# A change to a kernel

A Trainium2 kernel in raw Bass. Each change is traced through the code before it is run; then its result is given, and at the end why.

## The inputs

From the reference program:

~~~python
D_MODEL = 1024
BATCH = 1
SEQ = 512
DEPTH = 2
D_ATTN = 512
ATTN_HEADS = 4
ATTN_QK_DIM = 64
ATTN_V_DIM = 128
Q_BLOCK = 128
REL_BUCKETS = 32
REL_MAX_DISTANCE = 128
SUBLN_EPS = 1e-5
D_HYENA = 512
HYENA_ORDER = 2
HYENA_SHORT_CONV = 3
N_DIRS = 2
FILTER_BANDS = 16
FILTER_EMB = 2 * FILTER_BANDS + 1
FILTER_WIDTH = 64
FAST_DECAY_PCT = 0.3
SLOW_DECAY_PCT = 1.5
DECAY_TARGET = 1e-2
NORM_EPS = 1e-6
FILTER_CH = N_DIRS * HYENA_ORDER * D_HYENA
W_IN_COLS = 4 * D_ATTN + 4 * D_HYENA + 2 * D_MODEL
GDN_HEADS = 4
GDN_DK = 128
GDN_DV = 128
GDN_CHUNK = 64
CONV_K = 4
MLA_HEADS = 8
MLA_Q_LORA = 384
MLA_KV_LORA = 256
MLA_NOPE = 128
MLA_ROPE = 64
MLA_DV = 128
ROPE_THETA = 10000.0
LRU_WIDTH = 512
LRU_BLOCKS = 8
LRU_BW = LRU_WIDTH // LRU_BLOCKS
RG_C = 8.0
RMS_EPS = 1e-6
L2_EPS = 1e-6
GDN_WIDTH = GDN_HEADS * GDN_DV
MLA_WIDTH = MLA_HEADS * MLA_DV
MIX_WIDTH = GDN_WIDTH + MLA_WIDTH + LRU_WIDTH
MLA_QK = MLA_NOPE + MLA_ROPE
IN_WIDTH = sum(IN_SPLITS)
def setup_inputs(seed=0):
    out = dict(first_inputs(seed))
    for name, value in second_inputs(seed + 1).items():
        if name != "x":
            out[name + "_2"] = value
    return out
def setup_inputs(seed=0):
    import zlib
    import numpy as np
    out = dict(_drawn_inputs(seed))
    spreads = {}
    factors = {'conv_b': 6.359,
     'flt_b1': 3.507,
     'flt_b2': 2.712,
     'flt_freq': 8.0,
     'norm_gain_2': 8.0,
     'gdn_out_norm_2': 8.0,
     'mla_q_norm_2': 8.0,
     'mla_kv_norm_2': 8.0,
     'lru_conv_b_2': 4.9,
     'lru_b_r_2': 27.911,
     'lru_b_i_2': 8.0,
     'final_norm_2': 26.775}
    for name, (base, spread) in spreads.items():
        noise = np.random.default_rng([zlib.crc32(name.encode()), seed]).standard_normal(out[name].shape)
        drawn = base * np.exp(spread * noise) if base else spread * noise
        out[name] = __import__('jax').numpy.asarray(drawn.astype(out[name].dtype))
    for name, factor in factors.items():
        out[name] = (out[name] * factor).astype(out[name].dtype)
    return out
~~~

## The kernel

This version passes the check below. Parts that the changes do not touch are left out, as marked.

~~~python
import math
from contextlib import ExitStack
import numpy as np
import concourse.bass as bass
from concourse import mybir
ALU = mybir.AluOpType
ACT = mybir.ActivationFunctionType
AX = mybir.AxisListType
F32 = mybir.dt.float32
F32R = mybir.dt.float32r
P = 128
S = 512
D = 1024
KT = D // P
NT = S // P
DEPTH = 2
# ... lines 17 to 30 left out
MH = 8
# ... lines 32 to 44 left out
SPLIT = ("u", "q", "k", "v", "za", "zh", "gh", "ga", "lx", "gc", "gba", "lz", "mq", "mkv", "gz", "mz",
         "wo", "wo2")
PARTS = {"A0": 0, "M0": 1, "A1": 2, "M1": 3, "B0": 4, "V0": 5, "B1": 6, "V1": 7}
def columns(parts):
    at, n = {}, 0
    for name, k in parts:
        at[name] = n
        n += k
    return at, n
# ... lines 54 to 62 left out
    (0, "ut"): [("q", 0)], (0, "us"): [("q", j) for j in range(1, 4)] + [("k", j) for j in range(4)] + [("v", 0)],
    (0, "iy"): [("v", 1)], (1, "ut"): [("v", 2)],
    (1, "us"): [("v", 3)] + [("za", j) for j in range(4)] + [("zh", 0), ("zh", 1)],
}
BESIDE_ATTENTION = [[("gh", n)] if n < KT else [("ph", n - KT)] for n in range(H * NT)]
BESIDE_LATENT = [[] for _ in range(MH * NT)]
for _h in range(1, MH):
    BESIDE_LATENT[NT * _h] = [("mz", _h - 1)]
# ... lines 71 to 76 stand in the diff
        return [(kind, l, o, n) for n in range(8)]
    for l in range(DEPTH):
        jobs += [("ss", f"A{l}")] if l else []
        for j in range(12):
            jobs += [("mlp", l, j // 2)] if j in (0, 2, 4) else []
            jobs += [("u", l, j)]
            turn, tbs = FILTERS_AFTER.get(j, (0, ()))
            jobs += [("flt", l, turn, tb, d) for tb in tbs for d in range(DIRS)]
# ... lines 85 to 92 left out
        todo = [(h, i) for h in range(H) for i in range(NT)]
        for n, (h, i) in enumerate(todo):
            if n == 0:
                jobs += [("s", l, h, i, 0), ("s", l, h, i, 1)]
            if n + 1 < len(todo):
                jobs += [("s", l, *todo[n + 1], 0), ("s", l, *todo[n + 1], 1)]
            jobs += [(g, l, j) for g, j in BESIDE_ATTENTION[n]]
            jobs += [("wt", l, h, i)] + ([("o", l, h - 1)] if i == 0 and h else [])
        jobs += [("ga", l, 0), ("o", l, H - 1)]
# ... lines 102 to 110 stand in the diff
        jobs += [("lb", l, j) for j in range(8)] + [("gN", l)]
        jobs += [("gB", l, h, r) for h in range(H) for r in (1, 0)] + [("mkv", l, j) for j in range(3)]
        jobs += [(g, l, tt) for tt in range(NT) for g in ("kk", "qk")] + [(g, l, tt) for g in ("kN", "vN")
                                                                          for tt in range(NT)]
        jobs += [("qs", l), ("ks", l)] + [("X0", l, tt) for tt in range(NT)]
        for n in range(1, len(LEVELS)):
            jobs += ([("qr", l, n - 3)] if n >= 3 else []) + [("P", l, n, tt) for tt in range(NT)]
            jobs += [(g, l, n, tt) for tt in range(NT) for g in (("dXT", "dX") if n < len(LEVELS) - 1 else ("dXT",))]
        jobs += [("qr", l, 3)] + [(g, l, tt) for tt in range(NT) for g in ("w", "u_")]
        for ck in range(NC_):
            jobs += [("vn", l, ck), ("qn", l, ck)] + ([("su", l, ck)] if ck < NC_ - 1 else []) + [("oc", l, ck)]
        jobs += [("kn", l, h) for h in range(MH)] + [("on", l)]
        jobs += [("vv", l, h) for h in range(MH)] + [("nb", l, h) for h in range(H)]
        todo = [(h, i) for h in range(MH) for i in range(NT)]
        for n, (h, i) in enumerate(todo):
            jobs += ([("ms", l, h, i), ("ms", l, *todo[1])] if n == 0 else [])
            jobs += ([("ms", l, *todo[n + 2])] if n + 2 < len(todo) else [])
# ... lines 128 to 135 stand in the diff
    for job in psum_plan():
        g, l, n = job[0], job[1], job[-1]
        if g in SPLIT:
            split.append(job)
        if g == "wo2":
            direct.append((job, job))
        elif g in per and n % per[g] == 0:
            direct.append((job, (g, l, n + per[g] - 1)))
    return split, direct
def load_order():
    at = {job: n for n, job in enumerate(psum_plan())}
    split, direct = weight_chunks()
    todo = [(-9, "layer", 0), (-7, "transforms", 0), (-6, "bias rows", 0)]
    todo += [(at[split[n - 4]] + 0.1 if n >= 4 else -10 if n < 2 else -8, "split", n) for n in range(len(split))]
    for n in range(len(direct)):
        todo.append((-5 if n < 2 else at[direct[n - 2][1]] + 0.2, "direct", n))
    for l in range(DEPTH):
# ... lines 153 to 162 stand in the diff
STEPS = {
    "ones": (), "relb": (H,), "sq": (5, KT), "h": (5, KT), "h_hi": (8, KT), "h_lo": (8, KT // 2), "h_lo_odd": (8, KT // 2),
    "post": (DEPTH, KT), "x": (DEPTH, KT // 2), "x_odd": (DEPTH, KT // 2),
    "lam_sums": (DEPTH, 2), "lam_exp": (DEPTH,), "uc_mid": (DEPTH, 12),
    "lmax": (DEPTH, H, NT, 2), "exp": (DEPTH, H, NT, 2), "w": (DEPTH, H, NT), "o_sq": (DEPTH, H), "ya": (DEPTH, H),
    "mlp_arg": (DEPTH, 3), "mlp_sb": (DEPTH, 3), "decay": (DEPTH, ORDERS, 4), "pq1": (DEPTH, ORDERS, 4),
    "hg": (DEPTH, ORDERS), "yeo": (DEPTH, ORDERS, 4), "z_out": (DEPTH, ORDERS, 4), "zh_used": (DEPTH, 4),
    "ga_sig": (DEPTH, 2), "gh_sig": (DEPTH, 2), "gated": (DEPTH, KT), "post_sq": (DEPTH, KT),
# ... lines 171 to 177 left out
    "mmax": (DEPTH, MH, NT), "mp": (DEPTH, MH, NT), "mixed": (DEPTH, 12),
}
def program(nc, t):
    ctx = ExitStack()
    with ctx:
# ... lines 183 to 195 left out
        ones = sb("ones", [P, P])
# ... lines 197 to 209 left out
        def region(plan):
            at, n = {}, 0
            for name, size in plan:
                at[name] = n
                n += size
            assert n <= ARENA, n
            return at
        def view(at, name, *shape):
            n = int(np.prod(shape))
            a = arena[:, at[name]:at[name] + n]
# ... lines 220 to 223 left out
        HYENA = 16640
# ... lines 225 to 250 left out
        def tiles8(at):
            return arena[:, at:at + KT * S].rearrange("p (k s) -> p k s", k=KT)
        rb = region([("oa", 2048), ("oc", 2048), ("mq", 1536), ("mkv", 1024), ("kr", 512), ("v", 2048), ("lt", 2048),
                     ("kbe", 2048), ("XT", 2048), ("X", 2048), ("q", 2048), ("k", 2048), ("qg", 2048), ("at", 2048),
# ... lines 255 to 261 left out
        dtm, ltm = view(rb, "at", 4, H, P), view(rb, "lt", 4, H, P)
# ... lines 263 to 274 left out
        qn, kn = view({"qn": rb["lt"]}, "qn", MH, S), view({"kn": rb["XT"]}, "kn", MH, S)
        vn, PT = view({"vn": rb["q"]}, "vn", MH, S), view({"PT": rb["qg"]}, "PT", 2, 4, S)
        ob, pm = view({"ob": rb["Pm"]}, "ob", MH, S), view(rb, "spare", 3, S)
        zm, zg = qn, kn
        xs = {"A0": tiles8(HYENA), "A1": tiles8(HYENA), "B0": tiles8(HYENA), "B1": tiles8(rb["q"]), "F": tiles8(rb["q"])}
        hs = {"A0": tiles8(HYENA + KT * S), "B1": tiles8(rb["q"] + KT * S)}
        hs.update({"A1": hs["A0"], "B0": hs["A0"], "F": hs["B1"]})
        lu, lr, li, la, lbb = (view(rb, n, 4, S) for n in ("lt", "XT", "X", "qg", "at"))
# ... lines 283 to 299 left out
        PLACE = {job: (n % 8, n // 8 + 1) for n, job in enumerate(psum_plan())}
# ... lines 301 to 312 left out
        SPLIT_AT = {job: n for n, job in enumerate(split)}
        DIRECT_AT = {first: n for n, (first, last) in enumerate(direct)}
# ... lines 315 to 326 left out
        def after(name, *index):
            return steps[name], count(name, *index)
        def bank(*job):
            return banks[PLACE[job][0]]
        def filled(*job):
            return bank_full[PLACE[job][0]]
# ... lines 333 to 340 left out
        def _(sp):
            for half in range(2):
                k = slice(4 * half, 4 * half + 4)
                sp.dma_start(xs["A0"][:, k, :], t["xT"].rearrange("(k p) s -> p k s", p=P)[:, k, :]).then_inc(x_first[half], 16)
            for dst, src in ((con[:, :], t["con"]),
                             (colA[:, :, :], t["colA"]), (colB[:, :, :], t["colB"]), (sel[:, :], t["sel"]), (heads4[:, :, :], t["heads4"])):
                sp.dma_start(dst, src).then_inc(const_in, 16)
            for kind, n in load_order():
# ... lines 349 to 357 left out
                elif kind == "layer":
# ... lines 359 to 362 left out
                    for dst, src in ((mlpw[0:EMB, 0, :], t["w1"][n]), (mlpw[:, 1, :], t["w2"][n]),
                                     (mlpw[:, 2, :], t["w3"][n]), (mlpc[:, :], t["mlpc"][n]),
                                     (lamv[:, :, :], t["lamv"][n].partition_broadcast(P))):
                        sp.dma_start(dst, src).then_inc(layer_in, 16)
# ... lines 367 to 391 left out
                elif kind == "gate blocks":
                    sp.wait_ge(*(full("mo", n - 1, MH - 1) if n else full("ps", DEPTH - 1)))
                    sp.dma_start(lw[:, :, :, :], t["lru_w"][n]).then_inc(lru_in, 16)
                elif kind == "x in":
                    l = int(n[1])
                    if n[0] == "A":
                        sp.wait_ge(*after("ya", l, H - 1))
                    else:
                        sp.wait_ge(*full("mo", l, MH - 1))
                    if n == "A0":
                        sp.dma_start(xs["A1"], t["xT"].rearrange("(k p) s -> p k s", p=P)).then_inc(x_in, 16)
                    else:
                        sp.wait_ge(x_out, 16 * NORMS[n])
                        sp.dma_start(xs["B1"] if n[0] == "B" else xs[n], t["x_park"]).then_inc(x_in, 16)
                elif kind == "x out":
                    l = int(n[1])
                    if n[0] == "A":
                        sp.wait_ge(*after("x", l, KT // 2 - 1))
                        sp.wait_ge(*after("x_odd", l, KT // 2 - 1))
                    else:
                        sp.wait_ge(*read("wo2", l, KT - 1))
                    sp.dma_start(t["x_park"], xs["A1"] if n[0] == "A" else xs["B1"]).then_inc(x_out, 16)
            for k in range(0, KT, 2):
                sp.wait_ge(*after("h", "F", k + 1))
                sp.dma_start(t["out"].rearrange("(k p) s -> p k s", p=P)[:, k:k + 2, :],
                             hs["F"][:, k:k + 2, :]).then_inc(out_done, 16)
            sp.wait_ge(out_done, 16 * KT // 2)
        @block.tensor
        def _(pe):
            mm = nc.tensor.matmul
            order = iter(psum_plan())
            def take(*job):
                assert next(order) == job, job
                n, turn = PLACE[job]
                if turn > 1:
                    pe.wait_ge(bank_read[n], turn - 1)
                return banks[n]
            def direct_w(first, kt):
                n = DIRECT_AT[first]
                pe.wait_ge(direct_in[n % 2], 16 * (n // 2 + 1))
                return wdir[:, n % 2, :].rearrange("p (j k n) -> p j k n", k=kt, n=P) if kt in (2, 4, 8) \
                    else wdir[:, n % 2, 0:2 * kt * P].rearrange("p (j k n) -> p j k n", k=kt, n=P)
            def split_tile(*job, parts=None, ps=None):
                n = SPLIT_AT[job]
                wd = width(job)
                hi, lo = (part[:, n % 2, 0:KT * wd].rearrange("p (k n) -> p k n", k=KT) for part in (w_hi, w_lo))
                begun = ps is not None
                if not begun:
                    ps = take(*job)
                pe.wait_ge(hi_done, n + 1)
                for k in range(KT):
                    if parts:
                        pe.wait_ge(*after("h_hi", PARTS[parts], k))
                    mm(ps[0:wd, 0:S], hi[:, k, :].bitcast(F32R), h_hi[:, k, :].bitcast(F32R), start=k == 0 and not begun,
                       stop=False)
                if parts:
                    pe.wait_ge(lo_done, n + 1)
                    for k in range(KT):
                        mm(ps[0:wd, 0:S], lo[:, k, :].bitcast(F32R), h_hi[:, k, :].bitcast(F32R), start=False, stop=False)
                for k in range(KT):
                    if parts:
                        pe.wait_ge(*after("h_lo_odd" if k % 2 else "h_lo", PARTS[parts], k // 2))
                    ins = mm(ps[0:wd, 0:S], hi[:, k, :].bitcast(F32R), h_lo[:, k, :].bitcast(F32R), start=False,
                             stop=bool(parts) and k == KT - 1)
                if not parts:
                    pe.wait_ge(lo_done, n + 1)
                    for k in range(KT):
                        ins = mm(ps[0:wd, 0:S], lo[:, k, :].bitcast(F32R), h_hi[:, k, :].bitcast(F32R), start=False,
                                 stop=k == KT - 1)
                ins.then_inc(filled(*job), 1)
            def column_sums(job, tiles):
                ps = take(*job)
                for n, (src, wait) in enumerate(tiles):
# ... lines 465 to 470 stand in the diff
            pe.wait_ge(bias_in, 32)
            for h in range(H):
                for half in range(2):
                    job = ("bias", h, half)
                    ps = take(*job)
                    pe.wait_ge(*after("relb", h))
                    mm(ps[:, :], relw[:, h, :], onehot[:, half * 512:half * 512 + 512], start=True, stop=True).then_inc(filled(*job), 1)
            for l in range(DEPTH):
                ph = f"A{l}"
                if l:
                    column_sums(("ss", ph), [(hs[ph][:, k, :], ("sq", ph, k)) for k in range(KT)])
                def network(n):
                    ps = take("mlp", l, n)
                    if n == 0:
                        pe.wait_ge(layer_in, 16 * 5 * (l + 1))
                        pe.wait_ge(ztab_in, 16 * (l + 1))
                        mm(ps[0:FW, 0:S], mlpw[0:EMB, 0, :], ztab, start=True, stop=True).then_inc(filled("mlp", l, n), 1)
                    else:
                        pe.wait_ge(*after("mlp_sb", l, n - 1))
                        mm(ps[0:FW, 0:S], mlpw[:, n, :], aT[0:FW, :], start=True, stop=True).then_inc(filled("mlp", l, n), 1)
                def filters(o, tb):
                    for d in range(DIRS):
                        ps = take("flt", l, o, tb, d)
                        mm(ps[:, 0:512], aT[0:FW, tb:S:RES],
                           fwo[:, d, :], start=True, stop=True).then_inc(filled("flt", l, o, tb, d), 1)
                def tile(g, j):
                    if g in SPLIT:
                        split_tile(g, l, j)
                        return
                    per, kt, src = {"pa": (2, 4, za), "ph": (2, 4, uc)}[g]
                    ps = take(g, l, j)
                    w = direct_w((g, l, j - j % per), kt)
                    for k in range(kt):
                        ins = mm(ps[:, 0:S], w[:, j % per, k, :], src[:, k, :], start=k == 0, stop=k == kt - 1)
                    ins.then_inc(filled(g, l, j), 1)
                def filter_spectrum(o):
# ... lines 507 to 509 left out
                    for n, sums in enumerate(FS_SUMS):
                        ps = take("fs", l, o, n)
                        for k, (m, pm_, r) in enumerate(sums):
                            ins = mm(ps[:, 0:512], dft[:, m, :], pq[:, pm_, r, :], start=k == 0, stop=k == len(sums) - 1)
                        ins.then_inc(filled("fs", l, o, n), 1)
                def signal_spectrum(o):
                    for n, (part, r) in enumerate(US_SUMS):
                        ps = take("us", l, o, n)
                        mm(ps[:, 0:512], dft[:, 4 * part + r, :], uN[:, r, :], start=True,
                           stop=True).then_inc(filled("us", l, o, n), 1)
                network(0)
                for j in range(12):
                    if j in (2, 4):
                        network(j // 2)
                    split_tile("u", l, j, parts=None if j else ph)
# ... lines 525 to 533 left out
                for o in range(ORDERS):
# ... lines 535 to 539 left out
                    for tb in range(4):
                        ps = take("ut", l, o, tb)
                        for ct in range(4):
                            ins = nc.tensor.transpose(ps[:, ct * P:(ct + 1) * P], uc[:, ct, tb:S:RES], ident)
                        ins.then_inc(filled("ut", l, o, tb), 1)
# ... lines 545 to 552 left out
                    out = [take("iy", l, o, ct) for ct in range(4)]
                    for r in (0, 2, 1, 3):
                        pe.wait_ge(*after("yeo", l, o, (0, 2, 1, 3).index(r)))
                        for ct in range(4):
                            for part in range(2):
                                ins = mm(out[ct][:, r * P:(r + 1) * P], YEO[:, r, part, ct * P:(ct + 1) * P],
                                         idft[:, r, part, :], start=part == 0, stop=part == 1)
                            if r == RES - 1:
                                ins.then_inc(filled("iy", l, o, ct), 1)
# ... lines 562 to 564 left out
                for h in range(H):
                    ps = take("vt", l, h)
# ... lines 567 to 569 left out
                    ins.then_inc(filled("vt", l, h), 1)
                for j in range(2, 4):
                    tile("zh", j)
                def scores(h, i):
                    for cc in range(2):
                        ps = take("s", l, h, i, cc)
                        mm(ps[:, 0:S], qA[64 * cc:64 * cc + 64, h, i * P:(i + 1) * P],
                                    kA[64 * cc:64 * cc + 64, h, :], start=True, stop=True).then_inc(filled("s", l, h, i, cc), 1)
                def turn_w(h, i):
                    ps = take("wt", l, h, i)
# ... lines 580 to 582 left out
                    ins.then_inc(filled("wt", l, h, i), 1)
                def values(h):
                    ps = take("o", l, h)
                    pe.wait_ge(*read("wt", l, h, NT - 1))
                    for kb in range(NT):
                        ins = mm(ps[:, 0:S], vA[:, h, kb * P:(kb + 1) * P], WT[:, h % 2, kb, :],
                                 start=kb == 0, stop=kb == NT - 1)
                    ins.then_inc(filled("o", l, h), 1)
# ... lines 591 to 593 left out
                for n, (h, i) in enumerate(todo):
# ... lines 595 to 603 left out
                tile("ga", 0)
                values(H - 1)
                for h in range(H):
                    for j in BEFORE_HEAD_NORM[h]:
                        tile("ga", j)
                    column_sums(("os", l, h), [(tmp[:, h % 2, :], ("o_sq", l, h))])
                for j in BEFORE_HEAD_NORM[H]:
                    tile("ga", j)
# ... lines 612 to 623 stand in the diff
                        return
                    per, kt, src = {"qn": (2, 3, cq), "qr": (2, 3, cq), "kn": (4, 2, ckv)}[g]
                    ps = take(g, l, j)
                    w = direct_w((g, l, j - j % per), kt)
                    for k in range(kt):
                        ins = mm(ps[:, 0:S], w[:, j % per, k, :], src[:, k, :], start=k == 0, stop=k == kt - 1)
                    ins.then_inc(filled(g, l, j), 1)
                def row_sums(job, srcs, waits):
                    ps = take(*job)
                    for n, src in enumerate(srcs):
                        pe.wait_ge(*after(*waits[n]))
                        ins = mm(ps[0:H, 0:S], onecol[:, H - 1 - n:2 * H - 1 - n], src, start=n == 0, stop=n == H - 1)
                    ins.then_inc(filled(*job), 1)
                for j in range(4):
                    split_tile("lx", l, j, parts=None if j else ph)
                for j in range(4):
                    tile("gc", j)
                pe.wait_ge(lru_in, 16 * (l + 1))
                for j in range(4):
                    for gate in range(2):
                        ps = take("lg", l, j, gate)
                        pe.wait_ge(*read("lx", l, j))
                        for b in range(2):
                            ins = mm(ps[64 * b:64 * b + 64, 0:S], lw[64 * b:64 * b + 64, gate, j, 0:64],
                                     lu[64 * b:64 * b + 64, j, :], start=True, stop=True)
                        ins.then_inc(filled("lg", l, j, gate), 1)
                for j in range(4, 8):
                    tile("gc", j)
                tile("gba")
                for j in range(8, 12):
                    tile("gc", j)
# ... lines 655 to 661 left out
                for j in range(8):
                    ps = take("lb", l, j)
                    if j % 4 == 0:
                        pe.wait_ge(*after("l2_inv", l, j // 4))
                    mm(ps[:, 0:S], sel[:, (j % 4) * P:(j % 4 + 1) * P], (row_q, row_k)[j // 4],
                       start=True, stop=True).then_inc(filled("lb", l, j), 1)
                ps = take("gN", l)
# ... lines 669 to 674 left out
                ins.then_inc(filled("gN", l), 1)
                for h in range(H):
                    for r in (1, 0):
                        ps = take("gB", l, h, r)
                        mm(ps[:, 0:S], sel[:, h * P:(h + 1) * P], gates[:, r, :], start=True, stop=True).then_inc(filled("gB", l, h, r), 1)
# ... lines 680 to 683 left out
                for tt in range(NT):
                    for kind, other in (("kk", kB), ("qk", qB)):
                        ps = take(kind, l, tt)
                        for h in range(H):
                            ins = mm(ps[:, h * P:(h + 1) * P], kB[:, h, tt * P:(tt + 1) * P],
                                     other[:, h, tt * P:(tt + 1) * P], start=True, stop=True)
                        ins.then_inc(filled(kind, l, tt), 1)
                for kind, src in (("kN", kB), ("vN", vB)):
                    for tt in range(NT):
                        ps = take(kind, l, tt)
                        for h in range(H):
                            ins = nc.tensor.transpose(ps[:, h * P:(h + 1) * P], src[:, h, tt * P:(tt + 1) * P], ident)
                        ins.then_inc(filled(kind, l, tt), 1)
                column_sums(("qs", l), [(cqs[:, j, :], ("cq_sq", l, j)) for j in range(3)])
                column_sums(("ks", l), [(cqs[:, j, :], ("cq_sq", l, 3 + j)) for j in range(2)])
                for tt in range(NT):
                    ps = take("X0", l, tt)
# ... lines 701 to 703 left out
                    ins.then_inc(filled("X0", l, tt), 1)
                for n in range(1, len(LEVELS)):
# ... lines 706 to 709 left out
                    for tt in range(NT):
                        ps = take("P", l, n, tt)
                        pe.wait_ge(*(after("Mt", l, tt) if n == 1 else after("Mt_next", l, n - 2, tt)))
                        pe.wait_ge(*(read("dX", l, n - 1, tt) if n > 1 else read("X0", l, tt)))
                        for h in range(H):
                            ins = mm(ps[:, h * P:(h + 1) * P], Mt[:, tt, h, :], X[:, tt, h, :], start=True, stop=True)
                        ins.then_inc(filled("P", l, n, tt), 1)
                    for tt in range(NT):
                        pe.wait_ge(*read("P", l, n, tt))
                        pe.wait_ge(*(read("dXT", l, n - 1, tt) if n > 1 else after("XT0", l, tt)))
                        ps = take("dXT", l, n, tt)
                        for h in range(H):
                            ins = mm(ps[:, h * P:(h + 1) * P], Pm[:, tt, h, :], XT[:, tt, h, :], start=True, stop=True)
                        ins.then_inc(filled("dXT", l, n, tt), 1)
                        if n < len(LEVELS) - 1:
                            ps = take("dX", l, n, tt)
                            for h in range(H):
                                ins = mm(ps[:, h * P:(h + 1) * P], XT[:, tt, h, :], Pm[:, tt, h, :],
                                         start=True, stop=True)
                            ins.then_inc(filled("dX", l, n, tt), 1)
# ... lines 730 to 732 left out
                for tt in range(NT):
                    pe.wait_ge(*read("dXT", l, len(LEVELS) - 1, tt))
                    ps = take("w", l, tt)
                    for h in range(H):
                        ins = mm(ps[:, h * P:(h + 1) * P], kbe[:, tt, h, :], XT[:, tt, h, :], start=True, stop=True)
                    ins.then_inc(filled("w", l, tt), 1)
                    ps = take("u_", l, tt)
                    for h in range(H):
                        ins = mm(ps[:, h * P:(h + 1) * P], XT[:, tt, h, :], vb[:, tt, h, :], start=True, stop=True)
                    ins.then_inc(filled("u_", l, tt), 1)
# ... lines 743 to 745 left out
                for ck in range(NC_):
# ... lines 747 to 749 left out
                    ps = take("vn", l, ck)
                    for h in range(H):
                        ins = mm(ps[part, h * P:(h + 1) * P], wT[:, tt, h, part], st[:, ck % 2, h, :],
                                 start=True, stop=True)
                    ins.then_inc(filled("vn", l, ck), 1)
                    tile("qn", ck)
                    pe.wait_ge(*read("vn", l, ck))
                    if ck < NC_ - 1:
                        ps = take("su", l, ck)
                        for h in range(H):
                            ins = mm(ps[:, h * P:(h + 1) * P], kg[part, tt, h, :], vnew[part, tt % 2, h, :],
                                     start=True, stop=True)
                        ins.then_inc(filled("su", l, ck), 1)
                    ps = take("oc", l, ck)
                    for h in range(H):
                        mm(ps[:, h * CH:(h + 1) * CH], st[:, ck % 2, h, :], qg[:, h, ck * CH:(ck + 1) * CH],
                           start=True, stop=False)
                        ins = mm(ps[:, h * CH:(h + 1) * CH], vnew[part, tt % 2, h, :], dtm[part, tt, h, part],
                                 start=False, stop=True)
                    ins.then_inc(filled("oc", l, ck), 1)
                pe.wait_ge(*after("ckv_norm", l, 1))
                for h in range(MH):
                    tile("kn", h)
                row_sums(("on", l), [onsq[:, h, :] for h in range(H)], [("on_sq", l, h) for h in range(H)])
                for h in range(MH):
                    ps = take("vv", l, h)
                    w = direct_w(("vv", l, h - h % 4), 2)
                    for tt in range(NT):
                        for k in range(2):
                            ins = mm(ps[:, tt * P:(tt + 1) * P], ckv[:, k, tt * P:(tt + 1) * P], w[:, h % 4, k, :],
                                     start=k == 0, stop=k == 1)
                    ins.then_inc(filled("vv", l, h), 1)
                for h in range(H):
                    ps = take("nb", l, h)
                    if h == 0:
                        pe.wait_ge(*after("on_inv", l))
                    mm(ps[:, 0:S], sel[:, h * P:(h + 1) * P], row_q, start=True, stop=True).then_inc(filled("nb", l, h), 1)
                def mscores(h, i):
                    n = (i + 1) * P
                    off = ROPE * (h % 2)
                    ps = take("ms", l, h, i)
                    mm(ps[:, 0:n], qn[:, h, i * P:(i + 1) * P], kn[:, h, 0:n], start=True, stop=False)
                    mm(ps[:, 0:n], qr[off:off + ROPE, h // 2, i * P:(i + 1) * P], kr[off:off + ROPE, 0:n],
                                start=False, stop=True).then_inc(filled("ms", l, h, i), 1)
                def mturn(h, i):
                    ps = take("mt", l, h, i)
# ... lines 796 to 798 left out
                    ins.then_inc(filled("mt", l, h, i), 1)
                def mvalues(h):
                    ps = take("mo", l, h)
                    pe.wait_ge(*read("mt", l, h, NT - 1))
                    for kb in range(NT):
                        ins = mm(ps[:, kb * P:S], vn[:, h, kb * P:(kb + 1) * P], PT[:, h % 2, kb, kb * P:S],
                                 start=kb == 0, stop=kb == NT - 1)
                    ins.then_inc(filled("mo", l, h), 1)
                todo = [(h, i) for h in range(MH) for i in range(NT)]
                pe.wait_ge(*read("vv", l, MH - 1))
                mscores(*todo[0])
                mscores(*todo[1])
                for n, (h, i) in enumerate(todo):
                    if n + 2 < len(todo):
                        mscores(*todo[n + 2])
                    for g, j in BESIDE_LATENT[n]:
                        tile(g, j)
                    mturn(h, i)
                    if i == 0 and h:
                        mvalues(h - 1)
                mvalues(MH - 1)
# ... lines 820 to 834 stand in the diff
            steps_done = [0]
            def link(ins):
                steps_done[0] += 1
                ins.then_inc(act_step, 1)
                act.wait_ge(act_step, steps_done[0])
            act.dma_start(onehot, t["onehot"]).then_inc(bias_in, 16)
            act.dma_start(relb[:, :], t["rel_bias"]).then_inc(bias_in, 16)
            def split_weights(n):
# ... lines 843 to 849 left out
            def parts_hi(ph, src, wait):
                for k in range(KT):
                    act.wait_ge(*wait(k))
                    a(h_hi[:, k, :].bitcast(F32R), src[:, k, :], ACT.Copy).then_inc(up("h_hi", PARTS[ph], k), 1)
            def squares(ph, x_done):
                for k in range(KT):
                    if ph in ("B1", "F"):
                        await_split("wo2", NORMS[ph] - 3, k)
                    act.wait_ge(*x_done(k))
                    a(hs[ph][:, k, :], xs[ph][:, k, :], ACT.Square).then_inc(up("sq", ph, k), 1)
                    act.wait_ge(*after("sq", ph, k))
# ... lines 861 to 864 left out
            act.wait_ge(*after("ones"))
            squares("A0", lambda k: (x_first[k // 4], 16))
            root(("ss", "A0"), D, EPS6)
# ... lines 868 to 873 left out
            for l in range(DEPTH):
                ph = f"A{l}"
                ca = lambda name, n=0: colA[:, l, COL_A[name] + n:COL_A[name] + n + 1]
                if l:
                    squares(ph, lambda k: after("x_odd" if k % 2 else "x", l - 1, k // 2))
                    root(("ss", ph), D, EPS6)
                parts_hi(ph, hs[ph], lambda k: after("h", ph, k))
# ... lines 881 to 929 left out
                def signal_twos(o):
                    act.wait_ge(*after("hg", l, 1))
                    for n, (part, r) in enumerate(US_SUMS):
# ... lines 933 to 995 left out
                for n, (h, i) in enumerate(todo):
# ... lines 997 to 1010 left out
                for h in range(H):
                    for sq in ((0, 1), (2,), (3,), ())[h]:
                        if sq >= 2:
                            act.wait_ge(*full("os", l, sq - 2))
                        a(tmp[:, sq % 2, :], oA[:, sq, :], ACT.Square).then_inc(up("o_sq", l, sq), 1)
                        act.wait_ge(*after("o_sq", l, sq))
# ... lines 1017 to 1026 left out
                parts_hi(f"M{l}", PA, lambda k: after("gated", l, k))
                for j in range(KT):
                    await_split("wo", l, j)
                    a(PH[:, j, :], bank("wo", l, j)[:, 0:S], ACT.Copy).then_inc(release("wo", l, j), 1)
                    act.wait_ge(*read("wo", l, j))
                    a(hs["A0"][:, j, :], PH[:, j, :], ACT.Square).then_inc(up("post_sq", l, j), 1)
                root(("ps", l), D, EPS6)
            for l in range(DEPTH):
                ph = f"B{l}"
                cb = lambda name, n=0: colB[:, l, COL_B[name] + n:COL_B[name] + n + 1]
                squares(ph, lambda k: read("wo2", l - 1, k) if l else
                        after("x_odd" if k % 2 else "x", DEPTH - 1, k // 2))
                root(("ss", ph), D, EPS6)
                parts_hi(ph, hs[ph], lambda k: after("h", ph, k))
# ... lines 1041 to 1047 left out
                def conv_mid(j):
                    await_split("gc", l, j)
                    a(gqkv(j), bank("gc", l, j)[:, 0:S], ACT.Identity, scale=cb("gw", 36 + j),
# ... lines 1051 to 1064 left out
                for j in range(4):
                    await_split("lx", l, j)
                    a(lu[:, j, :], bank("lx", l, j)[:, 0:S], ACT.Identity, scale=cb("lw", 12 + j),
# ... lines 1068 to 1073 left out
                for j in range(4):
                    for gate, dst, bcol in ((0, lr, "br"), (1, li, "bi")):
                        act.wait_ge(*full("lg", l, j, gate))
                        a(dst[:, j, :], bank("lg", l, j, gate)[:, 0:S], ACT.Sigmoid, bias=cb(bcol, j)).then_inc(release("lg", l, j, gate), 1)
# ... lines 1078 to 1102 left out
                for j in range(12):
                    act.wait_ge(*read("gc", l, j))
# ... lines 1105 to 1136 left out
                for j in range(5):
                    if j == 3:
                        act.wait_ge(*full("qs", l))
                    src = cq[:, j, :] if j < 3 else ckv[:, j - 3, :]
                    a(cqs[:, j % 3, :], src, ACT.Square).then_inc(up("cq_sq", l, j), 1)
# ... lines 1142 to 1177 left out
                for h in range(MH):
                    keep(("kn", l, h), kn[:, h, :])
                row_root(("on", l), row_q, P)
                for h in range(MH):
                    keep(("vv", l, h), vn[:, h, :])
                act.wait_ge(*after("qr_sb", l, 3))
                todo = [(h, i) for h in range(MH) for i in range(NT)]
# ... lines 1185 to 1192 left out
                def mkeep(h, i):
                    act.wait_ge(*full("mt", l, h, i))
                    if i == 0 and h >= 2:
                        act.wait_ge(*full("mo", l, h - 2))
# ... lines 1197 to 1199 left out
                def keep_values(h):
                    act.wait_ge(*full("mo", l, h))
                    a(ob[:, h, :], bank("mo", l, h)[:, 0:S], ACT.Copy).then_inc(release("mo", l, h), 1)
                mexps(*todo[0])
                mexps(*todo[1])
                for n, (h, i) in enumerate(todo):
                    if n + 2 < len(todo):
                        mexps(*todo[n + 2])
                    for g, j in BESIDE_LATENT[n]:
                        keep((g, l, j), (zm if g == "mz" else zg)[:, j, :])
# ... lines 1210 to 1215 left out
                keep_values(MH - 1)
                keep(("mz", l, MH - 1), zm[:, MH - 1, :])
                a(zm[:, 4:8, :], zm[:, 4:8, :], ACT.Silu).then_inc(up("z_silu", l, 2), 1)
                parts_hi(f"V{l}", ob, lambda k: after("mixed", l, 4 + k))
            squares("F", lambda k: read("wo2", DEPTH - 1, k))
            root(("ss", "F"), D, EPS6)
        @block.vector
        def _(dve):
# ... lines 1224 to 1229 left out
            link(v.memset(ones[:, :], 1.0))
            link(v.memset(onecol[:, :], 0.0))
            link(v.memset(onecol[:, H - 1:H], 1.0))
            for n, val in enumerate((1e-6, 1e-5, 0.0, 1.0, 1.0)):
                link(v.memset(small[:, n:n + 1], val))
            v.memset(relw[:, :, :], 0.0).then_inc(up("ones",), 1)
            dve.wait_ge(*after("ones",))
# ... lines 1237 to 1243 left out
            def lo_odd(ph, src):
                for k in range(1, KT, 2):
                    dve.wait_ge(*after("h_hi", PARTS[ph], k))
                    v.tensor_tensor(h_lo[:, k, :].bitcast(F32R), src[:, k, :], h_hi[:, k, :],
                                    ALU.subtract).then_inc(up("h_lo_odd", PARTS[ph], k // 2), 1)
            def norm_in(ph, gain):
                dve.wait_ge(*read("ss", ph))
                recip()
                for k in range(KT):
                    v.scalar_tensor_tensor(hs[ph][:, k, :], xs[ph][:, k, :], gain(k), rs[:, :], ALU.mult, ALU.mult).then_inc(up("h", ph, k), 1)
                if ph != "F":
                    lo_odd(ph, hs[ph])
            for l in range(DEPTH):
                ph = f"A{l}"
# ... lines 1258 to 1414 left out
                for n, (h, i) in enumerate(todo):
# ... lines 1416 to 1422 left out
                        v.tensor_tensor(PH[:, j, :], bank("ph", l, j)[:, 0:S], PH[:, j, :], ALU.mult).then_inc(release("ph", l, j), 1)
# ... lines 1424 to 1431 left out
                for j in range(KT):
                    dve.wait_ge(*full("pa", l, j))
                    dve.wait_ge(*after("ga_sig", l, j // 4))
                    v.tensor_tensor(PA[:, j, :], bank("pa", l, j)[:, 0:S], PA[:, j, :], ALU.mult).then_inc(release("pa", l, j), 1)
                    dve.wait_ge(*read("pa", l, j))
                    dve.wait_ge(*read("ph", l, j))
                    v.tensor_tensor(PA[:, j, :], PA[:, j, :], PH[:, j, :], ALU.add).then_inc(up("gated", l, j), 1)
                lo_odd(f"M{l}", PA)
# ... lines 1440 to 1442 left out
                for k in range(KT):
                    v.scalar_tensor_tensor(PH[:, k, :], PH[:, k, :], ca("post", k), rs[:, :], ALU.mult,
                                           ALU.mult).then_inc(up("post", l, k), 1)
                    if k % 2:
                        dve.wait_ge(*after("post", l, k - 1))
                        v.tensor_tensor(xs["A0"][:, k - 1, :], xs["A0"][:, k - 1, :], PH[:, k - 1, :],
# ... lines 1449 to 1459 left out
            for l in range(DEPTH):
                ph = f"B{l}"
                cb = lambda name, n=0: colB[:, l, COL_B[name] + n:COL_B[name] + n + 1]
                norm_in(ph, lambda k: cb("norm", k))
                for j in range(4):
                    dve.wait_ge(*after("lx_mid", l, j))
                    ps = bank("lx", l, j)
                    for tap in (2, 1, 0):
# ... lines 1468 to 1470 left out
                        if tap == 0:
                            ins.then_inc(release("lx", l, j), 1)
                            dve.wait_ge(*read("lx", l, j))
                        else:
                            link(ins)
                def conv(j):
                    dve.wait_ge(*after("gc_mid", l, j))
                    ps = bank("gc", l, j)
                    for tap in (2, 1, 0):
# ... lines 1480 to 1482 left out
                        if tap == 0:
                            ins.then_inc(release("gc", l, j), 1)
                            dve.wait_ge(*read("gc", l, j))
# ... lines 1486 to 1533 left out
                for n, row in enumerate((row_q, row_k)):
# ... lines 1535 to 1663 left out
                todo = [(h, i) for h in range(MH) for i in range(NT)]
# ... lines 1665 to 1682 left out
                for n, (h, i) in enumerate(todo):
# ... lines 1684 to 1686 left out
                for j in range(8):
# ... lines 1688 to 1691 left out
                    else:
                        dve.wait_ge(*read("mo", l, j - 4))
                        v.tensor_tensor(ob[:, j - 4, :], ob[:, j - 4, :], zm[:, j - 4, :], ALU.mult).then_inc(up("mixed", l, j), 1)
                dve.wait_ge(*after("z_silu", l, 2))
                for j in range(4, MH):
                    dve.wait_ge(*read("mo", l, j))
                    v.tensor_tensor(ob[:, j, :], ob[:, j, :], zm[:, j, :], ALU.mult).then_inc(up("mixed", l, 4 + j), 1)
                lo_odd(f"V{l}", ob)
                dve.wait_ge(x_in, 16 * (DEPTH + l + 1))
                for k in range(KT):
                    dve.wait_ge(*full("wo2", l, k))
                    v.tensor_tensor(xs["F"][:, k, :], xs["F"][:, k, :], bank("wo2", l, k)[:, 0:S], ALU.add).then_inc(release("wo2", l, k), 1)
                    dve.wait_ge(*read("wo2", l, k))
            norm_in("F", lambda k: colB[:, 0, COL_B["fin"] + k:COL_B["fin"] + k + 1])
        @block.gpsimd
        def _(pool):
            starts = {}
            for l in range(DEPTH):
                for ph, src, job in ((f"A{l}", hs[f"A{l}"], ("u", l, 0)), (f"M{l}", PA, ("wo", l, 0)),
                                     (f"B{l}", hs[f"B{l}"], ("lx", l, 0)), (f"V{l}", ob, ("wo2", l, 0))):
                    starts[SPLIT_AT[job] + 2] = ph, src
# ... lines 1713 to 1718 left out
            def add_odd(l):
                for k in range(1, KT, 2):
                    pool.wait_ge(*after("post", l, k))
                    nc.gpsimd.tensor_tensor(xs["A0"][:, k, :], xs["A0"][:, k, :], PH[:, k, :],
                                            ALU.add).then_inc(up("x_odd", l, k // 2), 1)
            for n in range(len(split)):
                for l in range(DEPTH):
                    if n == SPLIT_AT["mz", l, 0] + 2:
                        next_blocks(l)
                    if n in starts and starts[n][0] == ("A1", "B0")[l]:
                        add_odd(l)
                if n in starts:
                    ph, src = starts[n]
                    for k in range(0, KT, 2):
                        pool.wait_ge(*after("h_hi", PARTS[ph], k))
                        nc.gpsimd.tensor_tensor(h_lo[:, k, :].bitcast(F32R), src[:, k, :], h_hi[:, k, :],
# ... lines 1735 to 1758 left out
def transforms():
# ... lines 1760 to 1762 left out
    for r in range(RES):
        n = RES * np.arange(P) + r
        th = np.pi * ((2 * k[None, :] + 1) * n[:, None] % (4 * S)) / (2 * S)
        for part, m in enumerate((np.cos(th), -np.sin(th))):
# ... lines 1767 to 1770 left out
def constants(t):
# ... lines 1772 to 1775 left out
    for n, s in enumerate(LEVELS):
# ... lines 1777 to 1786 left out
def kernel(**inputs):
# ... lines 1788 to 1793 left out
    def table(*parts):
        return np.stack([np.concatenate([cols(f(l)) for f in parts], 1) for l in range(DEPTH)], 1)
    w2 = x["w_in_2"]
    widths = (512, 512, 512, 4, 4, 512, QL, KVL, ROPE, 1024, 512, 512)
    cut = dict(zip(("gq", "gk", "gv", "gb", "ga", "gz", "mq", "mkv", "mkr", "mz", "lx", "lz"),
# ... lines 1799 to 1802 left out
    cut["gc"] = np.concatenate([cut["gq"], cut["gk"], cut["gv"]], -1)
    first = dict(zip(("q", "k", "v", "za", "u", "zh", "ga", "gh"),
                     np.split(x["w_in"], np.cumsum((512, 512, 512, 512, 1536, 512, 1024))[:].tolist(), axis=-1)))
    uq = x["mla_w_uq_2"].reshape(DEPTH, QL, MH, P + ROPE)
    ukv = x["mla_w_ukv_2"].reshape(DEPTH, KVL, MH, 2 * P)
    whole = {**cut, **{g: first[g] for g in ("q", "k", "v", "za", "u", "zh", "gh")}}
    whole["ga_"] = first["ga"]
    whole.update(pa=x["w_pa"], ph=x["w_ph"], wo=x["w_out"], qn=uq[..., :P].reshape(DEPTH, QL, -1),
                 qr=uq[..., P:].reshape(DEPTH, QL, -1), kn=ukv[..., :P].reshape(DEPTH, KVL, -1),
                 vv=ukv[..., P:].reshape(DEPTH, KVL, -1))
    whole["wo2"] = np.concatenate([x["w_out_2"][:, 1536:], x["w_out_2"][:, :1536]], 1)
    def chunk(g, l, n, tiles=1, rows=slice(None)):
        w = whole["ga_" if g == "ga" else g][l][rows, n * P:(n + tiles) * P]
        w = w.reshape(w.shape[0] // P, P, tiles, -1).transpose(1, 2, 0, 3).reshape(P, -1)
        return np.pad(w, ((0, 0), (0, CHUNK - w.shape[1])))
    split, direct = weight_chunks()
    w_split = np.stack([chunk(job[0], job[1], job[2] if len(job) > 2 else 0,
                              rows=slice(D, 2 * D) if job[0] == "wo2" else slice(None)) for job in split])
    w_direct = np.stack([chunk(a[0], a[1], a[2], b[2] - a[2] + 1,
                               rows=slice(0, D) if a[0] == "wo2" else slice(None)) for a, b in direct])
    lru = np.zeros((DEPTH, P, 2, 4, ROPE), np.float32)
    for g, n in enumerate(("lru_w_r_2", "lru_w_i_2")):
# ... lines 1825 to 1861 left out
~~~

## The check

Each version is built for the chip and then run in the instruction-level simulator with its race detector on. The run must end, and the outputs must be finite and agree with the reference within bounds. A version can fail by a data race, a semaphore race, a deadlock, NaN or inf, wrong values, a read of memory that it has not written, or a refusal by the build. The simulator fills memory that was never written with NaN and refuses most reads of bytes that still belong to an earlier tile.

## Change 1, to the kernel above

~~~diff
--- before.py
+++ after.py
@@ -71,6 +71,9 @@
 for _h, _n in enumerate((10, 18, 22, 26)):
     BESIDE_LATENT[_n] = [("gz", _h)]
 BEFORE_HEAD_NORM = [(1,), (2,), (3, 4), (5,), (6, 7)]
+LAG = 2
+def with_sums(tiles, sums):
+    return tiles[:LAG + 1] + [sums] + tiles[LAG + 1:]
 def psum_plan():
     jobs = [("ss", "A0")] + [("bias", h, half) for h in range(H) for half in range(2)]
     def transform(kind, l, o):
@@ -102,9 +105,10 @@
         for h in range(H):
             jobs += [("ga", l, j) for j in BEFORE_HEAD_NORM[h]] + [("os", l, h)]
         jobs += [("ga", l, j) for j in BEFORE_HEAD_NORM[H]]
-        jobs += [(g, l, j) for g in ("pa", "wo") for j in range(KT)] + [("ps", l)]
+        jobs += [("pa", l, j) for j in range(KT)] + with_sums([("wo", l, j) for j in range(KT)], ("ps", l))
     for l in range(DEPTH):
-        jobs += [("ss", f"B{l}")] + [("lx", l, j) for j in range(4)] + [("gc", l, j) for j in range(4)]
+        jobs += [] if l else [("ss", "B0")]
+        jobs += [("lx", l, j) for j in range(4)] + [("gc", l, j) for j in range(4)]
         jobs += [("lg", l, j, gate) for j in range(4) for gate in range(2)]
         jobs += [("gc", l, j) for j in range(4, 8)] + [("gba", l)] + [("gc", l, j) for j in range(8, 12)]
         jobs += [("lz", l, j) for j in range(4)] + [("l2", l, 0), ("mq", l, 0), ("l2", l, 1), ("mq", l, 1), ("mq", l, 2)]
@@ -128,8 +132,8 @@
             jobs += [(g, l, j) for g, j in BESIDE_LATENT[n]]
             jobs += [("mt", l, h, i)] + ([("mo", l, h - 1)] if i == 0 and h else [])
         jobs += [("mo", l, MH - 1)]
-        jobs += [("mz", l, MH - 1)] + [("wo2", l, j) for j in range(KT)]
-    return jobs + [("ss", "F")]
+        jobs += [("mz", l, MH - 1)] + with_sums([("wo2", l, j) for j in range(KT)], ("ss", "B1" if l == 0 else "F"))
+    return jobs
 def weight_chunks():
     split, direct = [], []
     per = {"pa": 2, "ph": 2, "qr": 2, "qn": 2, "kn": 4, "vv": 4}
@@ -153,10 +157,10 @@
         todo += [(at["flt", l, 0, 3, 1] + 0.3, "filter weights", l), (at["u", l, 9] + 0.3, "park", l),
                  (at["iy", l, 0, 3] + 0.3, "unpark", l),
                  (at["iy", l, 1, 3] + 0.3, "bias", l), (at["os", l, H - 1] + 0.3, "x in", f"A{l}"),
-                 (at["ps", l] + 0.3, "x out", f"A{l}"), (at["mo", l, MH - 1] + 0.4, "x in", f"B{l}")]
+                 (at["wo", l, KT - 1] + 0.3, "x out", f"A{l}"), (at["mo", l, MH - 1] + 0.4, "x in", f"B{l}")]
         if l:
             todo += [(at["os", l - 1, H - 1] + 0.4, "layer", l), (at["wo2", l - 1, KT - 1] + 0.3, "x out", f"B{l - 1}")]
-    todo += [(at["ps", DEPTH - 1] + 0.2, "gate blocks", 0), (at["mo", 0, MH - 1] + 0.3, "gate blocks", 1)]
+    todo += [(at["wo", DEPTH - 1, KT - 1] + 0.2, "gate blocks", 0), (at["mo", 0, MH - 1] + 0.3, "gate blocks", 1)]
     return [what for _, *what in sorted(todo)]
 NORMS = {"A0": 0, "A1": 1, "B0": 2, "B1": 3, "F": 4}
 LV = len(LEVELS)
@@ -465,6 +469,11 @@
                     pe.wait_ge(*after(*wait))
                     ins = mm(ps[:, 0:S], ones[:, :], src, start=n == 0, stop=n == len(tiles) - 1)
                 ins.then_inc(filled(*job), 1)
+            def column_sum(ps, job, src, wait, n):
+                pe.wait_ge(*after(*wait))
+                ins = mm(ps[:, 0:S], ones[:, :], src, start=n == 0, stop=n == KT - 1)
+                if n == KT - 1:
+                    ins.then_inc(filled(*job), 1)
             pe.wait_ge(*after("ones"))
             column_sums(("ss", "A0"), [(hs["A0"][:, k, :], ("sq", "A0", k)) for k in range(KT)])
             pe.wait_ge(const_in, 16 * NCONST)
@@ -612,12 +621,18 @@
                 pe.wait_ge(*after("ya", l, H - 1))
                 for j in range(KT):
                     tile("pa", j)
-                for j in range(KT):
-                    split_tile("wo", l, j, parts=None if j else f"M{l}")
-                column_sums(("ps", l), [(hs["A0"][:, k, :], ("post_sq", l, k)) for k in range(KT)])
+                for j in range(KT + LAG):
+                    if j < KT:
+                        split_tile("wo", l, j, parts=None if j else f"M{l}")
+                    if j == LAG:
+                        sums = take("ps", l)
+                    if j >= LAG:
+                        k = j - LAG
+                        column_sum(sums, ("ps", l), hs["A0"][:, k, :], ("post_sq", l, k), k)
             for l in range(DEPTH):
                 ph = f"B{l}"
-                column_sums(("ss", ph), [(hs[ph][:, k, :], ("sq", ph, k)) for k in range(KT)])
+                if l == 0:
+                    column_sums(("ss", ph), [(hs[ph][:, k, :], ("sq", ph, k)) for k in range(KT)])
                 def tile(g, j=None):
                     if g in SPLIT:
                         split_tile(*((g, l) if j is None else (g, l, j)))
@@ -820,15 +835,21 @@
                 tile("mz", MH - 1)
                 share = [(oc[:, j, :], ("lz_used", l, 3)) for j in range(4)] + \
                         [(oa[:, j, :], ("mixed", l, j)) for j in range(4)]
-                for j in range(KT):
-                    ps = take("wo2", l, j)
-                    w = direct_w(("wo2", l, j), KT)
-                    for k, (src, wait) in enumerate(share):
-                        if j == 0:
-                            pe.wait_ge(*after(*wait))
-                        mm(ps[:, 0:S], w[:, 0, k, :], src, start=k == 0, stop=False)
-                    split_tile("wo2", l, j, parts=None if j else f"V{l}", ps=ps)
-            column_sums(("ss", "F"), [(hs["F"][:, k, :], ("sq", "F", k)) for k in range(KT)])
+                nxt = "F" if l else "B1"
+                for j in range(KT + LAG):
+                    if j < KT:
+                        ps = take("wo2", l, j)
+                        w = direct_w(("wo2", l, j), KT)
+                        for k, (src, wait) in enumerate(share):
+                            if j == 0:
+                                pe.wait_ge(*after(*wait))
+                            mm(ps[:, 0:S], w[:, 0, k, :], src, start=k == 0, stop=False)
+                        split_tile("wo2", l, j, parts=None if j else f"V{l}", ps=ps)
+                    if j == LAG:
+                        sums = take("ss", nxt)
+                    if j >= LAG:
+                        k = j - LAG
+                        column_sum(sums, ("ss", nxt), hs[nxt][:, k, :], ("sq", nxt, k), k)
         @block.scalar
         def _(act):
             a = nc.scalar.activation
~~~

### Trace

1. The hunks, in order:
   - `LAG = 2` and `with_sums` are added, splitting a list after three tiles.
   - `psum_plan`: `("ps", l)` moves in among the eight `wo` jobs. `("ss", "B1")` and `("ss", "F")` move in among the `wo2` jobs. `("ss", "B0")` stays for l=0.
   - `load_order`: two keys move from `at["ps"]` to `at["wo", …, 7]`.
   - PE gains `column_sum`, one matmul per call, with the increment on the last.
   - PE's `wo` and `wo2` loops run to `KT + LAG`, and the standalone sums for `ps`, B1 and F go.

2. Does the PE order equal the plan, given `assert next(order) == job`? `tiles[:3] + [sums] + tiles[3:]` gives wo0, wo1, wo2, ps, wo3 … wo7. The loop takes wo0 at j=0, wo1 at j=1, then wo2 followed by `take("ps", l)` at j=2, and wo3 at j=3. At j=8 and 9 nothing is taken. The same holds for `wo2` with `nxt`: "B1" at l=0 and "F" at l=1, equal to the plan's choice. In the l=1 B loop both plan and PE skip the leading ss. The orders agree.

3. Banks. `PLACE` is `(n % 8, n // 8 + 1)`. With wo0 at index s, ps is at s+3, wo3 at s+4, and wo7 at s+8, which is wo0's bank. Jobs after the group keep their old indices, since nine jobs still fill s … s+8. wo7's `take` waits for the read of wo0. ACT's Copy releases wo0 after its fill, and sum 0 at j=2 already needed that read. The previous user of ps's bank is index s-5, a `pa` job released by DVE. `take` waits on it.

4. The ps group stays open across wo3 … wo7. Could another group's `start=True` clear its has-written bits? The Trainium skill (PSUM) states that `first_mm` clears only the 2 KiB bank holding its output. Indices s+4 … s+8 lie in the other banks, and s+11 is the first later job in ps's bank. That job's `take` waits for ps to be read. No sum is lost.

5. `column_sum` trips: k=0 has `start` true; k=1 … 6 have neither flag; k=7 has `stop` and `then_inc(filled("ps", l), 1)`. k runs j-2 from 0 to 7, so there is one increment. Sources and `ones` are the same operands as in `column_sums`, in the same order, so the arithmetic is unchanged. The skill's TensorE page has MATMULs complete in program order, so the one increment covers all eight.

6. Can PE and ACT wait on each other in the `wo` loop? PE's sum 0 waits for `post_sq` 0 after wo2 has been issued. ACT's trip 0 is `await_split("wo", l, 0)`, Copy, `read("wo", l, 0)`, Square. The body of `await_split` is left out. From `n % 2` in `w_hi` and `w_lo`, a refill for tile n+2 needs tile n finished. Tiles n, n+1 and n+2 all precede sum n on PE. Middle trip: at j=5 PE issues wo5, then waits for `post_sq` 3, and ACT needs wo3 full for that. Last trips: sums 6 and 7 follow wo7, which needs no later PE job. A refill of w_hi made on trip 7 would also be served by finished tiles. No printed line closes a cycle.

7. The `wo2` loop has a longer chain: PE sum 0 → `("sq", "B1", 0)` → ACT `squares` → `read("wo2", 0, 0)` → DVE's add → `x_in` at 16*(DEPTH+l+1) → SP's "x in" B0. SP places that at `at["mo", l, 7] + 0.4`, before every `wo2` key. It waits for `full("mo", l, 7)` and `x_out` 32, which A0's and A1's parks provide. Neither needs a `wo2` job. For l=1 `NORMS["B1"]` is 3, so `x_out` 48 needs the B0 park, issued after `read("wo2", 0, 7)` in the earlier layer. DVE reaches the adds after `lo_odd`, which needs `mixed` and `h_hi`. These also feed wo2 tile 0 directly. The chain has no edge back to PE's sum 0.

8. ACT reaches `squares("B1")` right after `parts_hi("V0")`, with nothing in between that waits for ss B1. `root` follows all eight squares. `squares("F")` is placed likewise. `NORMS[ph] - 3` gives layer 0 for B1 and 1 for F, right for the lag.

9. Are the squared tiles safe to read and overwrite? `hs["B1"]` is `tiles8(rb["q"] + KT * S)`, the `qg` and `at` space where `PT` lived. PE's reads of PT end with mo7, ahead of wo2 0 on the queue, and the Square on k waits for wo2 k to be read. The next writer is `norm_in`, behind `read("ss", ph)`, hence behind sum 7. For `hs["A0"]`, the next printed writer is squares of A1 or B0, behind `x`/`x_odd`, hence behind `post`. The DVE wait for ps sits in omitted lines 1440-1442, which the change leaves alone, and the job still fills only after sum 7.

10. Each sum has its own RAW wait: `pe.wait_ge(*after(*wait))` with `("post_sq", l, k)` or `("sq", nxt, k)`. The removed blocks carried exactly these waits, so none is lost. The lx tile 0 still waits for `h_hi` and `h_lo` of B1 through `parts`.

11. SP order: "x out" A was at ps+0.3, where ps followed wo7. Now it is at wo7+0.3. The split load keyed wo7+0.1 still comes before it, and the next tile's load after it. "gate blocks" 0 at wo7+0.2 waits for `full("ps", 1)`. Would it hold back a load that ps needs? Weights for all `wo` tiles carry keys four split tiles earlier, and the one at wo7+0.1 is already issued. Left at `at["ps"]`, the keys would now have fallen among the `wo` loads; the two edits prevent this. There are no ties at these keys, so `sorted` does not compare the kinds there.

12. Names: `sums` inside `filter_spectrum` is that function's own loop variable. `k` is reassigned to `j - LAG` after the share loop. At j=8 and 9 `ps` is unused. `weight_chunks` meets `("ss", "B1")` and `g in per and …` stops before the modulo. Split and direct orders do not change.

13. Weighing: orders, banks, flags and waits close on printed lines, apart from left-out ones such as the body of `await_split` and the DVE wait for ps. The riskiest new access is PE's read of `hs["B1"][:, k, :]` in the midst of the `wo2` loop, closed by `pe.wait_ge(*after(*wait))` and, for progress, by "x in" at `mo` + 0.4. A remaining hang would most likely come from the unseen split bookkeeping. The forecast is that the version passes.

Verdict before the run: it passes the check (chance of passing: 90 in 100).

### Result

The version passed the check. It also gave the right result on a Trainium2 chip.

## Why change 1 passed

A near version deadlocked:

~~~text
DeadlockException: Deadlock detected!
simulate(): machine quiescent with 56 timeline(s) still parked — deadlock:
  core 0 I-10968: parked on SemWait { wait: SyncWait { sync_type: semaphore, id: 188, ant_name: Some("raw_in1"), wait_mode: sem_ge_imm, wait_value: Some(448), wait_reg: None }, receive_overhead_ns: 8 }
  core 0 I-14308: parked on SemWait { wait: SyncWait { sync_type: semaphore, id: 182, ant_name: Some("bank_read3"), wait_mode: sem_ge_imm, wait_value: Some(26), wait_reg: None }, receive_overhead_ns: 7 }
[cut]
~~~

From that version to this one:

~~~diff
--- before.py
+++ after.py
@@ -158,8 +158,8 @@
                  (at["iy", l, 0, 3] + 0.3, "unpark", l),
                  (at["iy", l, 1, 3] + 0.3, "bias", l), (at["os", l, H - 1] + 0.3, "x in", f"A{l}"),
-                 (at["ps", l] + 0.3, "x out", f"A{l}"), (at["mo", l, MH - 1] + 0.4, "x in", f"B{l}")]
+                 (at["wo", l, KT - 1] + 0.3, "x out", f"A{l}"), (at["mo", l, MH - 1] + 0.4, "x in", f"B{l}")]
         if l:
             todo += [(at["os", l - 1, H - 1] + 0.4, "layer", l), (at["wo2", l - 1, KT - 1] + 0.3, "x out", f"B{l - 1}")]
-    todo += [(at["ps", DEPTH - 1] + 0.2, "gate blocks", 0), (at["mo", 0, MH - 1] + 0.3, "gate blocks", 1)]
+    todo += [(at["wo", DEPTH - 1, KT - 1] + 0.2, "gate blocks", 0), (at["mo", 0, MH - 1] + 0.3, "gate blocks", 1)]
     return [what for _, *what in sorted(todo)]
 NORMS = {"A0": 0, "A1": 1, "B0": 2, "B1": 3, "F": 4}
~~~

Moving `("ps", l)` between wo2 and wo3 also moves any SP work keyed to it. `load_order` is the in-order program of the SP queue. The split load of tile n is keyed `at[split[n - 4]] + 0.1`, so wo7's load is keyed to wo3. With wo0 at plan index s, ps is at s+3 and wo3 at s+4. In the near version `"x out"` for A0 has key s+3.3, ahead of wo7's load at s+4.1. That item waits for `after("x", l, KT // 2 - 1)`. x needs post, post needs the ps sums, and the last sum needs `post_sq` 7, hence wo7, whose weights SP has not yet requested. This is a cycle.

The message fits. Counting split jobs of layer 0 before wo gives 12+4+4+4+4+4+8+8 = 48, so wo7 is split index 55. The parked wait is `raw_in1` at 448 = 16·28, and 55//2+1 = 28 on odd slot 1 (the wait line itself is left out). The `bank_read3` wait is likely a consequence.

The passing version keys the item at `at["wo", l, KT - 1] + 0.3`, after every wo load. `"gate blocks"` 0 waits for `full("ps", DEPTH - 1)` and would block layer 1's wo7 load in the same way (not run). The deciding rule, SP's in-order waits, comes from the code, and the message supports it.

The trace in hindsight. The forecast was right. Step 11 decided it: it asked whether the moved keys would hold back a load that ps needs and closed this with the two edits. It did not name the load; of the `wo` loads, only wo7's, at wo3+0.1, falls behind ps+0.3. Step 7 closed the matching chain for `wo2` with "x in" at `mo` + 0.4. Step 6 rested on the left-out bodies of `await_split` and the weight splitting; the pass settles for the simulated run that this bookkeeping closes no cycle. Step 9 left the DVE wait for ps to omitted lines, and the pass is consistent with that wait.

To carry over. When a job moves earlier in a plan whose indices also sort another queue's work, recompute every key tied to that job, and check that no item which waits for the job's result now precedes a load that the result needs.
